# A change to a kernel

A Trainium2 kernel in Tile. Each change is traced through the code before it is run; then its result is given, and at the end why.

## The reference

~~~python
import jax, jax.numpy as jnp
from jax import lax
import numpy as np
D_MODEL = 1024
BATCH = 1
SEQ = 256
DEPTH = 2
D_MIX = D_MODEL
SB_WIDTH = D_MIX // 2
CONV_WIDTH = D_MIX - SB_WIDTH
SB_HEAD_DIM = 64
SB_HEADS = SB_WIDTH // SB_HEAD_DIM
CONV_K = 3
Q_BLOCK = 128
D_FF = 7 * D_MODEL // 2
N_EXPERTS = 8
TOP_K = 2
D_PLE = 256
N_DENSE = (DEPTH + 1) // 2
N_MOE = DEPTH // 2
D_IN_PROJ = 3 * SB_WIDTH + 3 * CONV_WIDTH
EPS = 1e-6
kernel_name = "hybrid_stickbreak_shortconv_moe_ple"
def rmsnorm(x, g):
    xf = x.astype(jnp.float32)
    y = xf * lax.rsqrt(jnp.mean(xf * xf, axis=-1, keepdims=True) + EPS)
    return (y * g.astype(jnp.float32)).astype(x.dtype)
def stick_breaking_attention(q, k, v):
    bsz, nh, s_len, dh = q.shape
    dtype = q.dtype
    qf = q.astype(jnp.float32)
    kf = k.astype(jnp.float32)
    vf = v.astype(jnp.float32)
    scale = 1.0 / np.sqrt(dh).astype(np.float32)
    n_blocks = s_len // Q_BLOCK
    q_blocks = qf.reshape(bsz, nh, n_blocks, Q_BLOCK, dh).transpose(2, 0, 1, 3, 4)
    key_pos = jnp.arange(s_len)
    def one_block(args):
        q_blk, blk_idx = args
        z = jnp.einsum('bhqd,bhkd->bhqk', q_blk, kf) * scale
        q_pos = blk_idx * Q_BLOCK + jnp.arange(Q_BLOCK)
        causal = key_pos[None, :] < q_pos[:, None]
        log_beta = jax.nn.log_sigmoid(z)
        log_one_minus = jnp.where(causal, jax.nn.log_sigmoid(-z), 0.0)
        later = lax.cumsum(log_one_minus, axis=3, reverse=True) - log_one_minus
        weights = jnp.where(causal, jnp.exp(log_beta + later), 0.0)
        return jnp.einsum('bhqk,bhkd->bhqd', weights, vf)
    out = lax.map(one_block, (q_blocks, jnp.arange(n_blocks)))
    out = out.transpose(1, 2, 0, 3, 4).reshape(bsz, nh, s_len, dh)
    return out.astype(dtype)
def causal_depthwise_conv(u, w, bias):
    ch = u.shape[-1]
    rhs = w.reshape(CONV_K, 1, ch).astype(u.dtype)
    out = lax.conv_general_dilated(
        u, rhs, window_strides=(1,), padding=[(CONV_K - 1, 0)],
        dimension_numbers=('NWC', 'WIO', 'NWC'), feature_group_count=ch)
    return out + bias.astype(u.dtype)
def swiglu(x, w1, w3, w2):
    return (jax.nn.silu(x @ w1) * (x @ w3)) @ w2
def moe_swiglu(x, router_w, w1, w3, w2):
    bsz, s_len, d = x.shape
    xt = x.reshape(bsz * s_len, d)
    logits = (xt @ router_w).astype(jnp.float32)
    top_vals, top_idx = lax.top_k(logits, TOP_K)
    gates = jax.nn.softmax(top_vals, axis=-1)
    combine = jnp.sum(jax.nn.one_hot(top_idx, N_EXPERTS, dtype=jnp.float32)
                      * gates[..., None], axis=1).astype(x.dtype)
    out = jnp.zeros_like(xt)
    for e in range(N_EXPERTS):
        out = out + combine[:, e:e + 1] * swiglu(xt, w1[e], w3[e], w2[e])
    return out.reshape(bsz, s_len, d)
def setup_inputs(seed: int = 0) -> dict:
    key = jax.random.key(seed)
    ks = jax.random.split(key, 24)
    def nrm(k, shape, scale):
        return jax.random.normal(k, shape, jnp.float32) * scale
    def gain(k, shape):
        return 1.0 + 0.02 * jax.random.normal(k, shape, jnp.float32)
    return {
        "x": nrm(ks[0], (BATCH, SEQ, D_MODEL), 1.0),
        "p": nrm(ks[1], (DEPTH, BATCH, SEQ, D_PLE), 1.0),
        "mix_norm_g": gain(ks[2], (DEPTH, D_MODEL)),
        "w_in": nrm(ks[3], (DEPTH, D_MODEL, D_IN_PROJ), D_MODEL ** -0.5),
        "q_norm_g": gain(ks[4], (DEPTH, SB_HEAD_DIM)),
        "k_norm_g": gain(ks[5], (DEPTH, SB_HEAD_DIM)),
        "conv_w": nrm(ks[6], (DEPTH, CONV_K, CONV_WIDTH), CONV_K ** -0.5),
        "conv_b": nrm(ks[7], (DEPTH, CONV_WIDTH), 0.02),
        "attn_out_g": gain(ks[8], (DEPTH, SB_WIDTH)),
        "conv_out_g": gain(ks[9], (DEPTH, CONV_WIDTH)),
        "w_o": nrm(ks[10], (DEPTH, D_MIX, D_MODEL), D_MIX ** -0.5),
        "ffn_norm_g": gain(ks[11], (DEPTH, D_MODEL)),
        "dense_w1": nrm(ks[12], (N_DENSE, D_MODEL, D_FF), D_MODEL ** -0.5),
        "dense_w3": nrm(ks[13], (N_DENSE, D_MODEL, D_FF), D_MODEL ** -0.5),
        "dense_w2": nrm(ks[14], (N_DENSE, D_FF, D_MODEL), D_FF ** -0.5),
        "router_w": nrm(ks[15], (N_MOE, D_MODEL, N_EXPERTS), D_MODEL ** -0.5),
        "moe_w1": nrm(ks[16], (N_MOE, N_EXPERTS, D_MODEL, D_FF), D_MODEL ** -0.5),
        "moe_w3": nrm(ks[17], (N_MOE, N_EXPERTS, D_MODEL, D_FF), D_MODEL ** -0.5),
        "moe_w2": nrm(ks[18], (N_MOE, N_EXPERTS, D_FF, D_MODEL), D_FF ** -0.5),
        "ple_norm_g": gain(ks[19], (DEPTH, D_MODEL)),
        "ple_gate_w": nrm(ks[20], (DEPTH, D_MODEL, D_MODEL), D_MODEL ** -0.5),
        "ple_proj_w": nrm(ks[21], (DEPTH, D_PLE, D_MODEL), D_PLE ** -0.5),
    }
def reference(x, p, mix_norm_g, w_in, q_norm_g, k_norm_g, conv_w, conv_b,
              attn_out_g, conv_out_g, w_o, ffn_norm_g, dense_w1, dense_w3, dense_w2,
              router_w, moe_w1, moe_w3, moe_w2, ple_norm_g, ple_gate_w, ple_proj_w):
    bsz, s_len, _ = x.shape
    h = x
    for i in range(DEPTH):
        a = rmsnorm(h, mix_norm_g[i])
        proj = a @ w_in[i]
        q, k, v = (proj[..., 0:SB_WIDTH],
                   proj[..., SB_WIDTH:2 * SB_WIDTH],
                   proj[..., 2 * SB_WIDTH:3 * SB_WIDTH])
        off = 3 * SB_WIDTH
        u, c_gate, b_gate = (proj[..., off:off + CONV_WIDTH],
                             proj[..., off + CONV_WIDTH:off + 2 * CONV_WIDTH],
                             proj[..., off + 2 * CONV_WIDTH:off + 3 * CONV_WIDTH])
        def heads(t):
            return t.reshape(bsz, s_len, SB_HEADS, SB_HEAD_DIM).transpose(0, 2, 1, 3)
        qh = rmsnorm(heads(q), q_norm_g[i])
        kh = rmsnorm(heads(k), k_norm_g[i])
        vh = heads(v)
        attn = stick_breaking_attention(qh, kh, vh)
        attn = attn.transpose(0, 2, 1, 3).reshape(bsz, s_len, SB_WIDTH)
        conv = b_gate * causal_depthwise_conv(c_gate * u, conv_w[i], conv_b[i])
        mixed = jnp.concatenate([rmsnorm(attn, attn_out_g[i]),
                                 rmsnorm(conv, conv_out_g[i])], axis=-1)
        h = h + mixed @ w_o[i]
        f = rmsnorm(h, ffn_norm_g[i])
        if i % 2 == 0:
            j = i // 2
            h = h + swiglu(f, dense_w1[j], dense_w3[j], dense_w2[j])
        else:
            j = i // 2
            h = h + moe_swiglu(f, router_w[j], moe_w1[j], moe_w3[j], moe_w2[j])
        gate = jax.nn.sigmoid(rmsnorm(h, ple_norm_g[i]) @ ple_gate_w[i])
        h = h + gate * (p[i] @ ple_proj_w[i])
    return h
_drawn_inputs = setup_inputs
def setup_inputs(seed=0):
    import zlib
    import numpy as np
    out = dict(_drawn_inputs(seed))
    spreads = {}
    factors = {'q_norm_g': 3.925,
     'k_norm_g': 7.594,
     'attn_out_g': 2.98,
     'conv_out_g': 2.71,
     'ple_norm_g': 29.512,
     'ffn_norm_g': 3.111}
    for name, (base, spread) in spreads.items():
        noise = np.random.default_rng([zlib.crc32(name.encode()), seed]).standard_normal(out[name].shape)
        drawn = base * np.exp(spread * noise) if base else spread * noise
        out[name] = __import__('jax').numpy.asarray(drawn.astype(out[name].dtype))
    for name, factor in factors.items():
        out[name] = (out[name] * factor).astype(out[name].dtype)
    return out
~~~

## The kernel

This version passes the check below. Parts that the changes do not touch are left out, as marked.

~~~python
from contextlib import ExitStack
import concourse.bass as bass
import concourse.tile as tile
from concourse import mybir
from concourse._compat import with_exitstack
F32 = mybir.dt.float32
BF16 = mybir.dt.bfloat16
F32R = mybir.dt.float32r
I32 = mybir.dt.int32
AF = mybir.ActivationFunctionType
ALU = mybir.AluOpType
AX = mybir.AxisListType
PSUM = bass.MemoryType.PSUM
P = 128
D = 1024
S = 256
NT = S // P
KD = D // P
NE = 8
NH = 8
DH = 64
NB = 7
AHEAD = 3
EPS = 1e-6
G_MIX, G_FFN, G_PLE = 0, 16, 32
G_ATT, G_CONV = 48, 56
C_W, C_B = 64, 88
G_Q, G_K = 96, 98
ROUTER = 100
NPAR = 164
C_ID, C_LT, C_GT, C_ONE, C_IOTA, C_E = 0, 128, 256, 384, 512, 640
NCONST = 704
@with_exitstack
def trunk(ctx: ExitStack, tc: tile.TileContext, a, out):
    nc = tc.nc
    pool = lambda name, bufs=1, **k: ctx.enter_context(tc.tile_pool(name=name, bufs=bufs, **k))
# ... lines 37 to 42 left out
    junkp = pool("junkp", 1)
    acc = pool("acc", 4, space=PSUM)
    mm = pool("mm", 2, space=PSUM)
    tp = pool("tp", 2, space=PSUM)
    par = const.tile([P, NPAR], F32, name="par")
    nc.sync.dma_start(par, a["par"])
    cst = const.tile([P, NCONST], F32, name="cst")
# ... lines 50 to 55 left out
    mhalf = const.tile([P, 8], F32, name="mhalf")
    nc.vector.memset(mhalf, -0.5)
    gqk = const.tile([P, 2], F32, name="gqk")
    nc.vector.scalar_tensor_tensor(gqk, par[:, G_Q:G_Q + 2], 0.125, par[:, G_K:G_K + 2],
                                   op0=ALU.mult, op1=ALU.mult)
    h = [state.tile([P, D], F32, name=f"h{t}") for t in range(NT)]
    def load(src, w=2048):
        raw = rawp.tile([P, w], F32, tag="raw", name="raw")
        nc.sync.dma_start(raw, src)
        return raw
    def split(raw, w=2048, pieces=1):
        wh = wp.tile([P, w], F32R, tag="wh", name="wh")
        wl = wp.tile([P, w], F32R, tag="wl", name="wl")
        n = w // pieces
        for i in range(pieces):
            cs = slice(i * n, (i + 1) * n)
            nc.scalar.copy(wh[:, cs], raw[:, cs])
            nc.vector.tensor_sub(wl[:, cs], raw[:, cs], wh[:, cs].bitcast(F32))
        return wh, wl
    plan = []
    for l in range(2):
        plan += [(a["w_in"][l, j, hf], 512 if j < 3 else S) for j in range(6) for hf in range(2)]
        plan += [(a["w_o"][l, n, i], 512) for i in range(2) for n in range(2)]
        emb = [(a["w_p"][l], D)]
        if l == 1:
            plan += emb
        for e in range(1 if l == 0 else NE):
            up = [a[n] if l == 0 else a[n][e] for n in (("d_w1", "d_w3") if l == 0 else ("m_w1", "m_w3"))]
            dn = a["d_w2"] if l == 0 else a["m_w2"][e]
            plan += [[(w[b, hf], 512) for w in up for hf in range(2)] + [(dn[b, hf], D) for hf in range(2)]
                     for b in range(NB)]
        if l == 0:
            plan += emb
        plan += [(a["w_g"][l, n, hf], 512) for n in range(2) for hf in range(2)]
    flat = []
    late = []
    for i, x in enumerate(plan):
        if isinstance(x, list):
            flat += x[:4] + late
            late = x[4:]
            if i + 1 == len(plan) or not isinstance(plan[i + 1], list):
                flat += late
                late = []
        else:
            flat.append(x)
    plan = flat
    ready = []
    used = [0]
    def prepare(upto):
        while len(ready) < min(upto, len(plan)):
            src, n = plan[len(ready)]
            w = src.shape[-1]
            ready.append([x.rearrange("p (k n) -> p k n", n=n) for x in split(load(src, w), w)])
    def weights(src=None, n=None):
        if src is not None:
            return [x.rearrange("p (k n) -> p k n", n=n) for x in split(load(src))]
        i = used[0]
        used[0] += 1
        prepare(i + AHEAD)
        w, ready[i] = ready[i], None
        return w
    def mm3(ps, lh, ll, rh, rl, start, stop):
        nc.tensor.matmul(ps, ll, rh, start=start, stop=False)
        nc.tensor.matmul(ps, lh, rl, start=False, stop=False)
        nc.tensor.matmul(ps, lh, rh, start=False, stop=stop)
    def rstd(dst, ss, n):
        ms = small.tile(list(ss.shape), F32, tag="ms", name="ms")
        nc.vector.tensor_scalar(ms, ss, 1.0 / n, EPS, op0=ALU.mult, op1=ALU.add)
        nc.gpsimd.tensor_tensor(dst, ms, mhalf[:, 0:ss.shape[-1]], op=ALU.pow)
    class TokenRstd:
        def __init__(self):
            self.ss = small.tile([P, 2, NT], F32, tag="ss", name="ss")
            self.r = None
        def part(self, n):
            for t in range(NT):
                junk = junkp.tile([P, 512], BF16, tag="junk", name="junk")
                nc.scalar.activation(junk, h[t][:, n * 512:(n + 1) * 512], AF.Square,
                                     accum_out=self.ss[:, n, t:t + 1])
        def done(self):
            nc.vector.tensor_add(self.ss[:, 0, :], self.ss[:, 0, :], self.ss[:, 1, :])
            self.r = small.tile([P, NT], F32, tag="r", name="r")
            rstd(self.r, self.ss[:, 0, :], D)
    def scaled_split(dh, dl, src, g):
        nc.scalar.activation(dh, src, AF.Identity, scale=g)
        nc.vector.scalar_tensor_tensor(dl, src, g, dh.bitcast(F32), op0=ALU.mult, op1=ALU.subtract)
    def x_tiles():
        return (xp.tile([P, KD, S], F32R, tag="xh", name="xh"),
                xp.tile([P, KD, S], F32R, tag="xl", name="xl"))
    class Transposed:
        def __init__(self, g0):
            self.g0 = g0
            self.h, self.l = x_tiles()
            self.rs = TokenRstd()
        def step(self, k, pl=tp, tag="t"):
            pt = pl.tile([P, 512], F32, tag=tag, name="pt")
            for t in range(NT):
                for kk in range(2):
                    nc.tensor.transpose(pt[:, kk * S + t * P:kk * S + (t + 1) * P],
                                        h[t][:, (k + kk) * P:(k + kk + 1) * P], ident)
            for kk in range(2):
                scaled_split(self.h[:, k + kk, :], self.l[:, k + kk, :], pt[:, kk * S:(kk + 1) * S],
                             par[:, self.g0 + k + kk:self.g0 + k + kk + 1])
        def rest(self):
            self.step(4)
            self.step(6)
            self.rs.part(0)
            self.rs.part(1)
            self.rs.done()
    def run(chunks, between=()):
        between = dict(between)
        for i, c in enumerate(chunks):
            c()
            for f in between.get(i, ()):
                f()
    def gemm_tokens(xh, xl, k0s, pss, done, srcs=None):
        chunks = []
        held = {}
        def chunk(i, t):
            if t == 0:
                held[i] = weights(*((srcs[i], 512) if srcs is not None else ()))
            if i == 0 and t == 0:
                held["ps"] = pss()
            wh, wl = held[i]
            ts = slice(t * P, (t + 1) * P)
            for k in range(4):
                kk = k0s[i] + k
                mm3(held["ps"][t], xh[:, kk, ts], xl[:, kk, ts], wh[:, k, :], wl[:, k, :],
                    start=(i == 0 and k == 0), stop=(i == len(k0s) - 1 and k == 3))
            if i == len(k0s) - 1:
                done(t, held["ps"][t])
        for i in range(len(k0s)):
            for t in range(NT):
                chunks.append(lambda i=i, t=t: chunk(i, t))
        return chunks
    def banks(name, pl=acc, tag="acc"):
        return lambda: [pl.tile([P, 512], F32, tag=tag, name=name) for _ in range(NT)]
    def mixer(l, xt, after):
        with tc.tile_pool(name="att", bufs=2) as ap, tc.tile_pool(name="att1", bufs=1) as a1:
            if l == 0:
                xh, xl = x_tiles()
                rs = TokenRstd()
                raw = rawp.tile([P, 4, 512], F32, tag="raw", name="raw")
                xr = rawp.tile([P, KD, S], F32, tag="raw", name="xr")
                wh = wp.tile([P, 4, 512], F32R, tag="wh", name="wh")
                wl = wp.tile([P, 4, 512], F32R, tag="wl", name="wl")
                ready.append((wh, wl))
                src = plan[0][0].rearrange("p (k n) -> p k n", n=512)
                for k in range(0, 4, 2):
                    nc.sync.dma_start(xr[:, k:k + 2, :], a["xT"][:, k:k + 2, :])
                    nc.sync.dma_start(raw[:, k:k + 2, :], src[:, k:k + 2, :])
                nc.sync.dma_start(xr[:, 4:8, :], a["xT"][:, 4:8, :])
                for k in range(KD):
                    scaled_split(xh[:, k, :], xl[:, k, :], xr[:, k, :], par[:, G_MIX + k:G_MIX + k + 1])
                    if k < 4:
                        nc.scalar.copy(wh[:, k, :], raw[:, k, :])
                        nc.vector.tensor_sub(wl[:, k, :], raw[:, k, :], wh[:, k, :].bitcast(F32))
            else:
                xh, xl, rs = xt.h, xt.l, xt.rs
            qk = rawp.tile([P, 2, 4, S], F32, tag="raw", name="qk")
            qT, kT = qk[:, 0], qk[:, 1]
            v = a1.tile([P, NT, 512], F32, tag="v", name="v")
            qn = {}
            def tokens_in():
                for t in range(NT):
                    nc.sync.dma_start(h[t], a["x"][t])
                rs.part(0)
                rs.part(1)
                rs.done()
                nc.sync.dma_start(cst, a["cst"])
            def qkv_done(j):
                def done(t, ps):
                    rt = rs.r[:, t:t + 1]
                    if j == 2:
                        nc.scalar.activation(v[:, t, :], ps, AF.Identity, scale=rt)
                        return
                    sq = a1.tile([P, 512], F32, tag="sq", name="sq")
                    nc.scalar.activation(sq, ps, AF.Square, scale=rt)
                    s8 = small.tile([P, NH], F32, tag="s8", name="s8")
                    nc.vector.reduce_sum(s8, sq.rearrange("p (a d) -> p a d", d=DH), axis=AX.X)
                    r8 = small.tile([P, NH], F32, tag="r8", name="r8")
                    rstd(r8, s8, DH)
                    nc.vector.tensor_scalar(r8, r8, rt, None, op0=ALU.mult)
                    n = ap.tile([P, 512], F32, tag="qn", name="qn")
                    nc.vector.tensor_mul(n.rearrange("p (a d) -> p a d", d=DH),
                                         ps.rearrange("p (a d) -> p a d", d=DH),
                                         r8.rearrange("p (a o) -> p a o", o=1).broadcast_to([P, NH, DH]))
                    qn[j, t] = n
                return done
            def head_T(j, t):
                def go():
                    pt = tp.tile([P, 512], F32, tag="t", name="pt")
                    n = qn.pop((j, t))
                    for c in range(4):
                        nc.tensor.transpose(pt[:, c * P:(c + 1) * P], n[:, c * P:(c + 1) * P], ident)
                    pv = pt.rearrange("p (c q) -> p c q", q=P)
                    if j == 0:
                        nc.vector.tensor_copy(qT[:, :, t * P:(t + 1) * P], pv)
                    else:
                        nc.scalar.activation(kT[:, :, t * P:(t + 1) * P], pv, AF.Identity, scale=gqk[:, l:l + 1])
                return go
            rbc = a1.tile([P, S], F32, tag="rbc", name="rbc")
            r2bc = a1.tile([P, S], F32, tag="r2bc", name="r2bc")
            def spread():
                rb = a1.tile([P, NT, P], F32, tag="rb", name="rb")
                prb = tp.tile([P, 512], F32, tag="t", name="prb")
                for t in range(NT):
                    nc.vector.tensor_scalar(rb[:, t, :], ones, rs.r[:, t:t + 1], None, op0=ALU.mult)
                    nc.tensor.matmul(prb[:, t * P:(t + 1) * P], rb[:, t, :], ident, start=True, stop=True)
                nc.scalar.copy(rbc, prb[:, 0:S])
                nc.scalar.activation(r2bc, prb[:, 0:S], AF.Square)
            mh, ml = x_tiles()
            sqs = [a1.tile([P, S], F32, tag=f"sqs{i}", name="sqs") for i in range(2)]
            def mixed(i, k, src):
                gcol = (G_ATT, G_CONV)[i] + l * 4 + k
                scaled_split(mh[:, i * 4 + k, :], ml[:, i * 4 + k, :], src, par[:, gcol:gcol + 1])
                if k == 0:
                    nc.scalar.activation(sqs[i], src, AF.Square)
                else:
                    sq = ap.tile([P, S], F32, tag="sqk", name="sqk")
                    nc.scalar.activation(sq, src, AF.Square)
                    nc.gpsimd.tensor_add(sqs[i], sqs[i], sq)
            mask = lt.rearrange("p (o q) -> p o q", o=1).broadcast_to([P, 2, P])
            hd = {}
            def scores(i):
                hp, hs = i // 2, slice(i % 2 * DH, (i % 2 + 1) * DH)
                z = acc.tile([P, 512], F32, tag="acc", name="z")
# ... lines 282 to 284 left out
                tt = ap.tile([P, 384], F32, tag="tt", name="tt", bufs=4)
# ... lines 286 to 288 left out
                sp = ap.tile([P, 3, P], F32, tag="sp", name="sp", bufs=3)
# ... lines 290 to 292 left out
                lb = ap.tile([P, 384], F32, tag="lb", name="lb", bufs=3)
                nc.vector.scalar_tensor_tensor(lb, zz, 0.0, tt, op0=ALU.min, op1=ALU.subtract)
                hd[i] = (sp, lb)
            def weigh(i):
                sp, lb = hd[i]
                later = acc.tile([P, 512], F32, tag="acc", name="later")
                nc.tensor.matmul(later[:, 0:384], gt, sp.rearrange("p c q -> p (c q)"), start=True, stop=False)
                nc.tensor.matmul(later[:, P:S], ones, sp[:, 2, :], start=False, stop=True)
                nc.vector.tensor_sub(lb, lb, later[:, 0:384])
                w = ap.tile([P, 3, P], F32, tag="tt", name="w", bufs=4)
                nc.scalar.activation(w.rearrange("p c q -> p (c q)"), lb, AF.Exp)
                nc.gpsimd.tensor_mul(w[:, 0:3:2, :], w[:, 0:3:2, :], mask)
                hd[i] = w
            def values(i):
                hp, hs = i // 2, slice(i % 2 * DH, (i % 2 + 1) * DH)
                w = hd.pop(i)
                if i % 2 == 0:
                    hd["po"] = tp.tile([P, 512], F32, tag="t", name="po")
                po = hd["po"]
                hc = slice(i * DH, (i + 1) * DH)
                nc.tensor.matmul(po[hs, 0:S], v[:, 0, hc], w.rearrange("p c q -> p (c q)")[:, 0:S],
                                 start=True, stop=False)
                nc.tensor.matmul(po[hs, P:S], v[:, 1, hc], w[:, 2, :], start=False, stop=True)
                if i % 2 == 1:
                    mixed(0, hp, po[:, 0:S])
            g = a1.tile([P, 4, S + 2], F32, tag="g", name="g")
            nc.vector.memset(g[:, :, 0:2], 0.0)
            held = {}
            def conv_chunk(j, c):
# ... lines 322 to 324 left out
                ps = mm.tile([P, 512], F32, tag="mm", name="pu")
# ... lines 326 to 333 left out
                else:
                    bs = a1.tile([P, S], F32, tag="bs", name="bs")
                    nc.vector.tensor_mul(bs, ps[:, 0:S], rbc)
                    cv = ap.tile([P, S], F32, tag="cv", name="cv")
# ... lines 338 to 371 left out
            def part_rstd(i):
                pss_ = tp.tile([P, 512], F32, tag="t", name="pss")
                for t in range(NT):
                    nc.tensor.matmul(pss_[:, t:t + 1], sqs[i][:, t * P:(t + 1) * P], ones[:, 0:1],
                                     start=True, stop=True)
                rm[i] = small.tile([P, NT], F32, tag=f"rm{i}", name="rm")
                rstd(rm[i], pss_[:, 0:NT], 512)
                while wait:
                    wait.pop(0)()
            def out_done(i, n):
                def done(t, ps):
                    def add():
                        hn = h[t][:, n * 512:(n + 1) * 512]
                        nc.vector.scalar_tensor_tensor(hn, ps, rm[i][:, t:t + 1], hn, op0=ALU.mult, op1=ALU.add)
                    if rm[i] is None:
                        wait.append(add)
                    else:
                        add()
                return done
            part = lambda i, n: gemm_tokens(mh, ml, (i * 4,), banks("po"), out_done(i, n))
            (c0, c1), (c2, c3), (c4, c5), (c6, c7) = part(0, 0), part(0, 1), part(1, 0), part(1, 1)
            c0(); c1()
# ... lines 394 to 398 left out
            c6()
            nxt.step(0)
            c7()
            nxt.step(2)
            return nxt
    def hidden_T(m, fp):
        pt = tp.tile([P, 512], F32, tag="t", name="pt")
        for c in range(4):
            nc.tensor.transpose(pt[:, c * P:(c + 1) * P], m[:, c * P:(c + 1) * P], ident)
        th = fp.tile([P, 4, P], F32R, tag="th", name="th")
        tl = fp.tile([P, 4, P], F32R, tag="tl", name="tl")
        pv = pt.rearrange("p (c q) -> p c q", q=P)
        nc.scalar.copy(th, pv)
        nc.vector.tensor_sub(tl, pv, th.bitcast(F32))
        return th, tl
    def dense(l, xt):
        with tc.tile_pool(name="ffn", bufs=4) as fp:
            xh, xl = xt.h, xt.l
            accs = [[None] * 2 for _ in range(NT)]
            def down(b, hf, hts):
                wh, wl = weights()
                for n in range(2):
                    ns = slice(n * 512, (n + 1) * 512)
                    for t in range(NT):
                        if accs[t][n] is None:
                            accs[t][n] = acc.tile([P, 512], F32, tag="acc", name="y")
                        th, tl = hts[t]
                        for c in range(2):
                            mm3(accs[t][n], th[:, hf * 2 + c, :], tl[:, hf * 2 + c, :],
                                wh[:, c, ns], wl[:, c, ns],
                                start=(b == 0 and hf == 0 and c == 0),
                                stop=(b == NB - 1 and hf == 1 and c == 1))
            prev = None
            for b in range(NB):
                ss = {}
                ms = {}
                def gate_done(t, ps):
                    ss[t] = fp.tile([P, 512], F32, tag="s", name="s")
                    nc.scalar.activation(ss[t], ps, AF.Silu, scale=xt.rs.r[:, t:t + 1])
                def up_done(t, ps):
                    ms[t] = fp.tile([P, 512], F32, tag="m", name="m")
                    nc.vector.scalar_tensor_tensor(ms[t], ps, xt.rs.r[:, t:t + 1], ss[t],
                                                   op0=ALU.mult, op1=ALU.mult)
                c1 = gemm_tokens(xh, xl, (0, 4), banks("p1", mm, "mm"), gate_done)
                c3 = gemm_tokens(xh, xl, (0, 4), banks("p3", mm, "mm"), up_done)
                run(c1 + c3, {0: [xt.rest]} if b == 0 else ())
                if prev is not None:
                    down(b - 1, 0, prev)
                    nxt = [hidden_T(ms[0], fp)]
                    down(b - 1, 1, prev)
                    nxt.append(hidden_T(ms[1], fp))
                    prev = nxt
                else:
                    prev = [hidden_T(ms[t], fp) for t in range(NT)]
            down(NB - 1, 0, prev)
            down(NB - 1, 1, prev)
            for n in range(2):
                for t in range(NT):
                    hn = h[t][:, n * 512:(n + 1) * 512]
                    nc.vector.tensor_add(hn, hn, accs[t][n])
    class Route:
        def __init__(self, l):
            self.l = l
            self.rs = TokenRstd()
            self.hh = rawp.tile([P, NT, D], F32R, tag="raw", name="hh")
            self.hl = rawp.tile([P, NT, D], F32R, tag="raw", name="hl")
            self.hT = xp.tile([P, KD, S], F32, tag="xh", name="hT")
            self.lg = [mm.tile([P, 512], F32, tag="mm", name="plg") for _ in range(NT)]
            self.rg = const.tile([P, KD, NE], F32, tag="rg", name="rg")
# ... lines 468 to 470 left out
            self.bits = const.tile([P, 2, P], BF16, tag="bits", name="bits")
            nc.vector.tensor_copy(self.bits[:, 0, :], lt)
            nc.vector.tensor_copy(self.bits[:, 1, :], ones)
        def half(self, n, t):
            pt = tp.tile([P, 4, P], F32, tag="t", name="pt")
            for k in range(4):
                nc.tensor.transpose(pt[:, k, :], h[t][:, (n * 4 + k) * P:(n * 4 + k + 1) * P], ident)
            ts = slice(t * P, (t + 1) * P)
            nc.scalar.copy(self.hT[:, n * 4:n * 4 + 2, ts], pt[:, 0:2, :])
            nc.vector.tensor_copy(self.hT[:, n * 4 + 2:n * 4 + 4, ts], pt[:, 2:4, :])
        def step(self, k):
            self.half(0, k // 2)
        def logits(self, n, t):
            for k in range(n * 4, n * 4 + 4):
                nc.tensor.matmul(self.lg[t][:, 0:NE], self.hT[:, k, t * P:(t + 1) * P], self.rg[:, k, :],
                                 start=(k == 0), stop=(k == KD - 1))
        def parts(self, n):
            cs = slice(n * 512, (n + 1) * 512)
            for t in range(NT):
                nc.scalar.copy(self.hh[:, t, cs], h[t][:, cs])
                nc.vector.tensor_sub(self.hl[:, t, cs], h[t][:, cs], self.hh[:, t, cs].bitcast(F32))
        def choose(self, fill, mp, rp):
            self.mp, self.rp = mp, rp
            sh4 = [P, NT, NE, NE]
            lg = rp.tile([P, NT, NE], F32, tag="lg", name="lg")
            for t in range(NT):
                nc.vector.tensor_copy(lg[:, t, :], self.lg[t][:, 0:NE])
            own = lg.rearrange("p t (e o) -> p t e o", o=1).broadcast_to(sh4)
            oth = lg.rearrange("p t (o f) -> p t o f", o=1).broadcast_to(sh4)
            big = rp.tile(sh4, F32, tag="big", name="big")
            eq = rp.tile(sh4, F32, tag="eq", name="eq")
            nc.vector.tensor_tensor(eq, oth, own, op=ALU.is_equal)
            nc.vector.tensor_tensor(big, oth, own, op=ALU.is_gt)
            eqf = eq.rearrange("p t e f -> p t (e f)")
            nc.vector.tensor_mul(eqf, eqf, cst[:, C_E:C_E + 64].rearrange("p (o x) -> p o x", o=1)
                                 .broadcast_to([P, NT, 64]))
            nc.vector.tensor_add(big, big, eq)
            rank = rp.tile([P, NT, NE], F32, tag="rank", name="rank")
            nc.vector.reduce_sum(rank, big, axis=AX.X)
            sel = mp.tile([P, NT, NE], F32, tag="sel", name="sel")
            selb = rp.tile([P, NT, NE], BF16, tag="selb", name="selb")
            nc.vector.tensor_single_scalar(selb, rank, 1.5, op=ALU.is_lt)
            nc.vector.tensor_single_scalar(sel, rank, 1.5, op=ALU.is_lt)
            pp = tp.tile([P, 512], F32, tag="t", name="ppos")
            ltb, oneb = self.bits[:, 0, :], self.bits[:, 1, :]
            fill[0]()
            nc.tensor.matmul(pp[:, 0:8], ltb, selb[:, 0, :], start=True, stop=True)
            nc.tensor.matmul(pp[:, 8:16], ltb, selb[:, 1, :], start=True, stop=False)
            nc.tensor.matmul(pp[:, 8:16], oneb, selb[:, 0, :], start=False, stop=True)
            nc.tensor.matmul(pp[:, 16:24], oneb, selb[:, 0, :], start=True, stop=False)
            nc.tensor.matmul(pp[:, 16:24], oneb, selb[:, 1, :], start=False, stop=True)
            pos = mp.tile([P, NT, NE], F32, tag="pos", name="pos")
            nc.vector.tensor_copy(pos.rearrange("p t e -> p (t e)"), pp[:, 0:16])
            self.sel, self.pos, self.lgs, self.cnts = sel, pos, lg, pp
            fill[1]()
        def gates(self):
            mp, rp, r, lg = self.mp, self.rp, self.rs.r, self.lgs
            bc = lambda c: c.rearrange("p (t o) -> p t o", o=1).broadcast_to([P, NT, NE])
            self.r = mp.tile([P, NT], F32, tag="rk", name="rk")
            nc.vector.tensor_copy(self.r, r)
            nc.vector.tensor_mul(lg, lg, bc(r))
            top = rp.tile([P, NT], F32, tag="top", name="top")
            nc.vector.reduce_max(top, lg, axis=AX.X)
            gate = mp.tile([P, NT, NE], F32, tag="gate", name="gate")
            nc.vector.tensor_sub(gate, lg, bc(top))
            nc.scalar.activation(gate, gate, AF.Exp)
            nc.vector.tensor_mul(gate, gate, self.sel)
            den = rp.tile([P, NT], F32, tag="den", name="den")
            nc.vector.reduce_sum(den, gate, axis=AX.X)
            nc.vector.reciprocal(den, den)
            nc.vector.tensor_mul(gate, gate, bc(den))
            cmax = rp.tile([P, 1], F32, tag="cmax", name="cmax")
            nc.vector.reduce_max(cmax, self.cnts[:, 16:24], axis=AX.X)
            self.cnt = mp.tile([P, 1], I32, tag="cnt", name="cnt")
            nc.vector.tensor_copy(self.cnt, cmax)
            self.gate = gate
    class Gather:
        def __init__(self, rt, pos, es, mp):
            self.rt, self.n, self.mp = rt, len(es), mp
            self.sl = mp.tile([P, NT, self.n, P], F32R, tag="sl", name="sl")
            for t in range(NT):
                for i, e in enumerate(es):
                    nc.vector.tensor_scalar(self.sl[:, t, i, :], iota, pos[:, t, e], rt.sel[:, t, e],
                                            op0=ALU.is_equal, op1=ALU.mult)
            self.h, self.l = x_tiles()
        def step(self, k):
            w = self.n * P
            pt = tp.tile([P, 512], F32, tag="t", name="pg")
            for kk in range(2):
                i = 0
                for t in range(NT):
                    for src in (self.rt.hl, self.rt.hh):
                        nc.tensor.matmul(pt[:, kk * S:kk * S + w], src[:, t, (k + kk) * P:(k + kk + 1) * P],
                                         self.sl[:, t, :, :].rearrange("p i s -> p (i s)"),
                                         start=(i == 0), stop=(i == 2 * NT - 1))
                        i += 1
            for kk in range(2):
                gc = G_FFN + self.rt.l * 8 + k + kk
                scaled_split(self.h[:, k + kk, 0:w], self.l[:, k + kk, 0:w], pt[:, kk * S:kk * S + w],
                             par[:, gc:gc + 1])
        def slots(self, i):
            pt = tp.tile([P, 512], F32, tag="t", name="psl")
            sl = [self.sl[:, t, i, :].bitcast(F32) for t in range(NT)]
            for t in range(NT):
                nc.tensor.transpose(pt[:, t * P:(t + 1) * P], sl[t], ident)
            for t in range(NT):
                nc.tensor.matmul(pt[:, S:S + 1], sl[t], self.rt.r[:, t:t + 1], start=(t == 0), stop=(t == NT - 1))
            slT = self.mp.tile([P, S], F32R, tag="slT", name="slT")
            rk = self.mp.tile([P, 1], F32, tag="rslot", name="rslot")
            nc.vector.tensor_copy(rk, pt[:, S:S + 1])
            nc.vector.tensor_copy(slT, pt[:, 0:S])
            return slT, rk
    def expert_up(ws, b, g, i, rk, fp):
        ts = slice(i * P, (i + 1) * P)
        st = {}
        def chunk(j, hf):
            if hf == 0:
                st[j] = mm.tile([P, 512], F32, tag="mm", name="pe")
            wh, wl = weights(*((ws[j](b, hf), 512) if ws else ()))
            for k in range(4):
                kk = hf * 4 + k
                mm3(st[j], g.h[:, kk, ts], g.l[:, kk, ts], wh[:, k, :], wl[:, k, :],
                    start=(kk == 0), stop=(kk == KD - 1))
            if hf == 1:
                if j == 0:
                    st["s"] = fp.tile([P, 512], F32, tag="s", name="s")
                    nc.scalar.activation(st["s"], st[0], AF.Silu, scale=rk())
                else:
                    st["m"] = fp.tile([P, 512], F32, tag="m", name="m")
                    nc.vector.scalar_tensor_tensor(st["m"], st[1], rk(), st["s"], op0=ALU.mult, op1=ALU.mult)
        return [lambda j=j, hf=hf: chunk(j, hf) for j in range(2) for hf in range(2)], st
    def expert_down(w2, b, ht, ys):
        def chunk(hf):
            if b == 0 and hf == 0:
                ys.extend(acc.tile([P, 512], F32, tag="acc", name="y") for _ in range(2))
            th, tl = ht
            wh, wl = weights(*((w2(b, hf), D) if w2 else ()))
            for n in range(2):
                ns = slice(n * 512, (n + 1) * 512)
                for c in range(2):
                    mm3(ys[n], th[:, hf * 2 + c, :], tl[:, hf * 2 + c, :], wh[:, c, ns], wl[:, c, ns],
                        start=(b == 0 and hf == 0 and c == 0), stop=(b == NB - 1 and hf == 1 and c == 1))
        return [lambda: chunk(0), lambda: chunk(1)]
    def y_split(ys, y, n):
        if not y:
            t = rawp.tile([P, 2, D], F32R, tag="raw", name="y")
            y.extend((t[:, 0], t[:, 1]))
        ns = slice(n * 512, (n + 1) * 512)
        nc.scalar.copy(y[0][:, ns], ys[n])
        nc.vector.tensor_sub(y[1][:, ns], ys[n], y[0][:, ns].bitcast(F32))
    def combine(y, slT, gcol, n):
        ns = slice(n * 512, (n + 1) * 512)
        for t in range(NT):
            pc = tp.tile([P, 512], F32, tag="t", name="pc")
            nc.tensor.matmul(pc, slT[:, t * P:(t + 1) * P], y[1][:, ns], start=True, stop=False)
            nc.tensor.matmul(pc, slT[:, t * P:(t + 1) * P], y[0][:, ns], start=False, stop=True)
            nc.vector.scalar_tensor_tensor(h[t][:, ns], pc, gcol(t), h[t][:, ns], op0=ALU.mult, op1=ALU.add)
    class Moe:
        def __init__(self, rt, m1, mp):
            self.rt, self.m1, self.mp = rt, m1, mp
        def pair(self, p):
            return Gather(self.rt, self.rt.pos, [slice(e, e + 1) for e in (2 * p, 2 * p + 1)], self.mp)
        def route(self, fill):
            mp, rt = self.mp, self.rt
            rt.logits(0, 0)
            rt.logits(0, 1)
            rt.half(1, 0)
            rt.half(1, 1)
            rt.logits(1, 0)
            rt.logits(1, 1)
            rt.parts(1)
            rt.choose(fill[0:2], self.m1, self.m1)
            g = self.pair(0)
            fill[2]()
            g.step(0)
            g.step(2)
            fill[3]()
            g.step(4)
            g.step(6)
            rt.rs.part(0)
            rt.rs.part(1)
            rt.rs.done()
            rt.gates()
            return g
        def main(self, first):
            mp, rt = self.mp, self.rt
            col = lambda e: slice(e, e + 1)
            g = {0: first}
            ys = {e: [] for e in range(NE)}
            yp = {e: [] for e in range(NE)}
            ht = None
            sT = {}
            for e in range(NE):
                gcol = lambda t, e=e - 1: rt.gate[:, t, col(e)]
                for b in range(NB):
                    up, st = expert_up(None, b, g[e // 2], e % 2, lambda: sT[e][1], mp)
                    pe_, pb = (e, b - 1) if b else (e - 1, NB - 1)
                    dn = expert_down(None, pb, ht, ys[pe_]) if pe_ >= 0 else ()
                    up[0]()
                    if b == 0:
                        sT[e] = g[e // 2].slots(e % 2)
                    up[1]()
                    if b == 1 and e:
                        combine(yp[e - 1], sT[e - 1][0], gcol, 0)
                    up[2]()
                    if b == 1 and e:
                        combine(yp[e - 1], sT[e - 1][0], gcol, 1)
                    up[3]()
                    if e % 2 == 1 and e < NE - 1:
                        if b == 2:
                            g[e // 2 + 1] = self.pair(e // 2 + 1)
                        if 3 <= b < 7:
                            g[e // 2 + 1].step((b - 3) * 2)
                    if dn:
                        dn[0]()
                    ht = hidden_T(st["m"], mp)
                    if dn:
                        dn[1]()
                        if pb == NB - 1:
                            y_split(ys[pe_], yp[pe_], 0)
                            y_split(ys[pe_], yp[pe_], 1)
            e = NE - 1
            dn = expert_down(None, NB - 1, ht, ys[e])
            run(dn)
            for n in range(2):
                y_split(ys[e], yp[e], n)
                combine(yp[e], sT[e][0], lambda t: rt.gate[:, t, col(e)], n)
        def over(self):
            rt, mp = self.rt, self.mp
            pos2 = self.m1.tile([P, NT, NE], F32, tag="pos2", name="pos2")
            nc.vector.tensor_single_scalar(pos2, rt.pos, float(-P), op=ALU.add)
            with tc.For_i(0, NE, 1) as e:
                ce = bass.ds(e, 1)
                g = Gather(rt, pos2, [ce], mp)
                for k in range(0, KD, 2):
                    g.step(k)
                slT, rk = g.slots(0)
                ys, y = [], []
                w = lambda name: (lambda b, hf: a[name][ce, b, hf].rearrange("o p n -> (o p) n"))
                for b in range(NB):
                    up, st = expert_up([w("m_w1"), w("m_w3")], b, g, 0, lambda: rk, mp)
                    run(up)
                    run(expert_down(w("m_w2"), b, hidden_T(st["m"], mp), ys))
                for n in range(2):
                    y_split(ys, y, n)
                    combine(y, slT, lambda t: rt.gate[:, t, ce], n)
    def embedding(l, pp_):
        pp = pp_.tile([P, NT, D], F32, tag="pp", name="pp")
        st = {}
        def go(t, n):
            if not st:
                raw = load(a["pT"][l].rearrange("p k s -> p (k s)"), 2 * S)
                st["p"] = [pp_.tile([P, 2, S], F32R, tag=n, name=n) for n in ("ph", "pl")]
                ph, pl = [x.rearrange("p k s -> p (k s)") for x in st["p"]]
                nc.scalar.copy(ph, raw)
                nc.vector.tensor_sub(pl, raw, ph.bitcast(F32))
                st["w"] = weights()
            ph, pl = st["p"]
            wh, wl = st["w"]
            ts = slice(t * P, (t + 1) * P)
            ns = slice(n * 512, (n + 1) * 512)
            ps = acc.tile([P, 512], F32, tag="acc", name="ppp")
            for k in range(2):
                mm3(ps, ph[:, k, ts], pl[:, k, ts], wh[:, k, ns], wl[:, k, ns], start=(k == 0), stop=(k == 1))
            nc.scalar.copy(pp[:, t, ns], ps)
        return [lambda t=t, n=n: go(t, n) for t in range(NT) for n in range(2)], pp
    def gated_embedding(l, pp, xt, p2, nxt=None, src=None):
        def done(n):
            def f(t, ps):
                for c in range(2):
                    cs = slice(n * 512 + c * S, n * 512 + (c + 1) * S)
                    sg = p2.tile([P, S], F32, tag="sg", name="sg")
                    nc.scalar.activation(sg, ps[:, c * S:(c + 1) * S], AF.Sigmoid, scale=xt.rs.r[:, t:t + 1])
                    nc.vector.tensor_mul(sg, sg, pp[:, t, cs])
                    if l == 0:
                        nc.vector.tensor_add(h[t][:, cs], h[t][:, cs], sg)
                    else:
                        nc.vector.tensor_add(sg, sg, h[t][:, cs])
                        nc.sync.dma_start(out[t][:, cs], sg)
            return f
        c = []
        for n in range(2):
            c += gemm_tokens(xt.h, xt.l, (0, 4), banks("pgate"), done(n), None if src is None else [src[n, 0], src[n, 1]])
        between = {0: [xt.rest]}
        res = {}
        if nxt is not None:
            def make():
                res["x"] = nxt()
                res["x"].step(0)
            between[6] = [make]
            between[7] = [lambda: res["x"].step(2)]
        run(c, between)
        return res.get("x")
    with tc.manual_schedule(engines={mybir.EngineType.PE}):
        ffn = mixer(0, None, lambda: Transposed(G_FFN))
        dense(0, ffn)
        with tc.tile_pool(name="ple", bufs=1) as pp_, tc.tile_pool(name="ple2", bufs=4) as p2:
# ... lines 768 to 770 left out
            xt = Transposed(G_PLE)
            xt.step(0)
            prep[2]()
            xt.step(2)
            prep[3]()
            mix = gated_embedding(0, pp, xt, p2, lambda: Transposed(G_MIX + 8))
        rt = mixer(1, mix, lambda: Route(1))
        rt.parts(0)
        with tc.tile_pool(name="moe1", bufs=1) as m1, tc.tile_pool(name="moe2", bufs=2) as mp, \
                tc.tile_pool(name="ple2", bufs=4) as p2:
            prep, pp = embedding(1, m1)
            moe = Moe(rt, m1, mp)
            first = moe.route(prep)
            with tc.manual_schedule(engines={mybir.EngineType.Activation, mybir.EngineType.DVE}):
                moe.main(first)
            def last(src=None):
                xt = Transposed(G_PLE + 8)
                xt.step(0)
                xt.step(2)
                gated_embedding(1, pp, xt, p2, None, src)
            n = nc.values_load(rt.cnt[0:1, 0:1], min_val=0, max_val=S)
            last()
# ... lines 793 to 795 left out
def _layout(inp):
# ... lines 797 to 799 left out
    def rows(w, kb, nb):
        lead = w.shape[:-2]
        k, n = w.shape[-2:]
        w = w.reshape(*lead, k // (kb * P), kb, P, n // nb, nb)
        i = len(lead)
        w = w.transpose(*range(i), i + 3, i, i + 2, i + 1, i + 4)
        return c(w.reshape(*lead, n // nb, k // (kb * P), P, kb * nb))
    def down(w):
        lead = w.shape[:-2]
        w = w.reshape(*lead, NB, 2, 2, P, D)
        i = len(lead)
        return c(w.transpose(*range(i), i, i + 1, i + 3, i + 2, i + 4).reshape(*lead, NB, 2, P, 2 * D))
    w_in = np.empty((2, 6, 2, P, 2048), np.float32)
    w_in[:, 0:3] = rows(f["w_in"][:, :, 0:1536], 4, 512)
    w_in[:, 3:6] = rows(f["w_in"][:, :, 1536:], 8, 256).reshape(2, 3, 2, P, 2048)
    par = np.empty((P, NPAR), np.float32)
    col = lambda g, n: g.reshape(2, n, P).transpose(2, 0, 1).reshape(P, 2 * n)
    par[:, G_MIX:G_MIX + 16] = col(f["mix_norm_g"], 8)
    par[:, G_FFN:G_FFN + 16] = col(f["ffn_norm_g"], 8)
# ... lines 819 to 827 left out
    cst = np.zeros((P, NCONST), np.float32)
    cst[:, C_ID:C_ID + P] = i[:, None] == i[None]
    cst[:, C_LT:C_LT + P] = i[:, None] < i[None]
    cst[:, C_GT:C_GT + P] = i[:, None] > i[None]
    cst[:, C_ONE:C_ONE + P] = 1.0
    cst[:, C_IOTA:C_IOTA + P] = i[None]
    e = np.arange(NE)
    cst[:, C_E:C_E + 64] = (e[None, :] < e[:, None]).reshape(1, 64)
    return {
        "x": c(f["x"].reshape(NT, P, D)),
# ... lines 838 to 849 left out
        "m_w3": rows(f["moe_w3"][0], 4, 512),
        "m_w2": down(f["moe_w2"][0]),
    }
def kernel(**inputs):
# ... lines 854 to 858 left out
    aps = {n: nc.dram_tensor(n, v.shape, mybir.dt.from_np(v.dtype), kind="ExternalInput").ap()
           for n, v in arrays.items()}
    out = nc.dram_tensor("out", (NT, P, D), F32, kind="ExternalOutput").ap()
# ... lines 862 to 866 left out
~~~

## The check

Each version is built for the chip and then run in the instruction-level simulator with its race detector on. The run must end, and the outputs must be finite and agree with the reference within bounds. A version can fail by a data race, a semaphore race, a deadlock, NaN or inf, wrong values, a read of memory that it has not written, or a refusal by the build. The simulator fills memory that was never written with NaN and refuses most reads of bytes that still belong to an earlier tile. Tile gives a tile its slot at its first write; tiles of one tag take their slots in the order in which the code first writes them, while other ready work may be reordered; a deadlock over slots is found when the kernel is built.

## Change 1, to the kernel above

~~~diff
--- before.py
+++ after.py
@@ -101,11 +101,12 @@
     plan = flat
     ready = []
     used = [0]
+    pieces = [4]
     def prepare(upto):
         while len(ready) < min(upto, len(plan)):
             src, n = plan[len(ready)]
             w = src.shape[-1]
-            ready.append([x.rearrange("p (k n) -> p k n", n=n) for x in split(load(src, w), w)])
+            ready.append([x.rearrange("p (k n) -> p k n", n=n) for x in split(load(src, w), w, pieces[0])])
     def weights(src=None, n=None):
         if src is not None:
             return [x.rearrange("p (k n) -> p k n", n=n) for x in split(load(src))]
@@ -514,6 +515,7 @@
             pp = tp.tile([P, 512], F32, tag="t", name="ppos")
             ltb, oneb = self.bits[:, 0, :], self.bits[:, 1, :]
             fill[0]()
+            fill[1]()
             nc.tensor.matmul(pp[:, 0:8], ltb, selb[:, 0, :], start=True, stop=True)
             nc.tensor.matmul(pp[:, 8:16], ltb, selb[:, 1, :], start=True, stop=False)
             nc.tensor.matmul(pp[:, 8:16], oneb, selb[:, 0, :], start=False, stop=True)
@@ -522,7 +524,7 @@
             pos = mp.tile([P, NT, NE], F32, tag="pos", name="pos")
             nc.vector.tensor_copy(pos.rearrange("p t e -> p (t e)"), pp[:, 0:16])
             self.sel, self.pos, self.lgs, self.cnts = sel, pos, lg, pp
-            fill[1]()
+            fill[2]()
         def gates(self):
             mp, rp, r, lg = self.mp, self.rp, self.rs.r, self.lgs
             bc = lambda c: c.rearrange("p (t o) -> p t o", o=1).broadcast_to([P, NT, NE])
@@ -553,9 +555,9 @@
                     nc.vector.tensor_scalar(self.sl[:, t, i, :], iota, pos[:, t, e], rt.sel[:, t, e],
                                             op0=ALU.is_equal, op1=ALU.mult)
             self.h, self.l = x_tiles()
-        def step(self, k):
+        def step(self, k, pl=tp, tag="t"):
             w = self.n * P
-            pt = tp.tile([P, 512], F32, tag="t", name="pg")
+            pt = pl.tile([P, 512], F32, tag=tag, name="pg")
             for kk in range(2):
                 i = 0
                 for t in range(NT):
@@ -603,7 +605,7 @@
         def chunk(hf):
             if b == 0 and hf == 0:
                 ys.extend(acc.tile([P, 512], F32, tag="acc", name="y") for _ in range(2))
-            th, tl = ht
+            th, tl = ht()
             wh, wl = weights(*((w2(b, hf), D) if w2 else ()))
             for n in range(2):
                 ns = slice(n * 512, (n + 1) * 512)
@@ -639,14 +641,13 @@
             rt.logits(1, 0)
             rt.logits(1, 1)
             rt.parts(1)
-            rt.choose(fill[0:2], self.m1, self.m1)
+            rt.choose(fill, self.m1, self.m1)
             g = self.pair(0)
-            fill[2]()
             g.step(0)
             g.step(2)
+            g.step(4, acc, "acc")
+            g.step(6, acc, "acc")
             fill[3]()
-            g.step(4)
-            g.step(6)
             rt.rs.part(0)
             rt.rs.part(1)
             rt.rs.done()
@@ -656,18 +657,20 @@
             mp, rt = self.mp, self.rt
             col = lambda e: slice(e, e + 1)
             g = {0: first}
+            sT = {0: first.slots(0)}
             ys = {e: [] for e in range(NE)}
             yp = {e: [] for e in range(NE)}
             ht = None
-            sT = {}
             for e in range(NE):
                 gcol = lambda t, e=e - 1: rt.gate[:, t, col(e)]
                 for b in range(NB):
                     up, st = expert_up(None, b, g[e // 2], e % 2, lambda: sT[e][1], mp)
                     pe_, pb = (e, b - 1) if b else (e - 1, NB - 1)
-                    dn = expert_down(None, pb, ht, ys[pe_]) if pe_ >= 0 else ()
+                    dn = expert_down(None, pb, lambda: ht, ys[pe_]) if pe_ >= 0 else ()
                     up[0]()
-                    if b == 0:
+                    if (e, b) == (0, 1):
+                        ht = hidden_T(ht, mp)
+                    if b == 0 and e:
                         sT[e] = g[e // 2].slots(e % 2)
                     up[1]()
                     if b == 1 and e:
@@ -683,14 +686,14 @@
                             g[e // 2 + 1].step((b - 3) * 2)
                     if dn:
                         dn[0]()
-                    ht = hidden_T(st["m"], mp)
+                    ht = hidden_T(st["m"], mp) if dn else st["m"]
                     if dn:
                         dn[1]()
                         if pb == NB - 1:
                             y_split(ys[pe_], yp[pe_], 0)
                             y_split(ys[pe_], yp[pe_], 1)
             e = NE - 1
-            dn = expert_down(None, NB - 1, ht, ys[e])
+            dn = expert_down(None, NB - 1, lambda: ht, ys[e])
             run(dn)
             for n in range(2):
                 y_split(ys[e], yp[e], n)
@@ -710,7 +713,8 @@
                 for b in range(NB):
                     up, st = expert_up([w("m_w1"), w("m_w3")], b, g, 0, lambda: rk, mp)
                     run(up)
-                    run(expert_down(w("m_w2"), b, hidden_T(st["m"], mp), ys))
+                    ht = hidden_T(st["m"], mp)
+                    run(expert_down(w("m_w2"), b, lambda: ht, ys))
                 for n in range(2):
                     y_split(ys, y, n)
                     combine(y, slT, lambda t: rt.gate[:, t, ce], n)
@@ -781,6 +785,7 @@
             prep, pp = embedding(1, m1)
             moe = Moe(rt, m1, mp)
             first = moe.route(prep)
+            pieces[0] = 2
             with tc.manual_schedule(engines={mybir.EngineType.Activation, mybir.EngineType.DVE}):
                 moe.main(first)
             def last(src=None):
~~~

### Trace

1. The hunks, in order:
   - `pieces = [4]`: `prepare` splits each streamed weight in `pieces[0]` column slices (tags raw, wh, wl).
   - `choose`: `fill[1]()` moves before the position matmuls, and `fill[2]()` is called at its end (tags acc, t).
   - `Gather.step(self, k, pl=tp, tag="t")`: the PSUM pool becomes selectable.
   - `expert_down`: `th, tl = ht` becomes `th, tl = ht()`, inside `chunk`.
   - `route`: passes the whole `fill` list, puts steps 4 and 6 in acc, and calls `fill[3]` after them.
   - `main`: `first.slots(0)` moves before the loop, the first `hidden_T` is deferred to (e, b) = (0, 1), and `expert_down` gets `lambda: ht`.
   - `over`: a local `ht` and a lambda.
   - `pieces[0] = 2` before `moe.main`.

2. Does a four-piece split cover each weight? `w` is the source's last dimension. `_layout` gives 4*512, 8*256 or 2*1024, so 2048 for w_in, m_w3 and the down weights shown. With pieces 4, n = 512 and the slices are 0:512, 512:1024, 1024:1536 and 1536:2048. With pieces 2 they are 0:1024 and 1024:2048. `nc.scalar.copy(wh[:, cs], raw[:, cs])` and the subtraction write every column before a matmul reads it. The layer 0 first weight is pushed to `ready` by `mixer` and does not pass here. Operands remain SBUF on ScalarE and VectorE. The pool depths lie in left-out lines; the tile count does not grow.

3. Are all four embedding quarters still made once? `choose` now runs fill 0, 1 and 2, and `route` runs `fill[3]()`, so (t, n) = (0,0), (0,1), (1,0), (1,1) each occur once. `st` is empty only in the first, which also takes the one plan entry through `weights()`. The plan for l == 1 places `emb` before the expert weights, and `moe.main` takes the latter, so the order of consumption matches.

4. PSUM in `route`: `pp` (name ppos) keeps a tag t slot until `gates` reads `self.cnts[:, 16:24]`. tp has 2 slots, so steps 0 and 2 pass in turn through the other. The acc writes in order are fill 0, 1, 2, step 4, step 6, fill 3: six tiles over four slots. Step 6 is the fifth and needs fill 0's tile released, which is done by `nc.scalar.copy(pp[:, t, ns], ps)`; that copy needs nothing later on PE. The acc tile is [P, 512] F32, one 2 KiB bank, and step 4 fills columns 0:256 and 256:512 with w = 2*128. Two accumulation groups share the bank, but the kk = 0 group ends before the kk = 1 group starts; the Trainium skill's PSUM page says the second `first_mm` clears only bits, not data, so the first sums stay. No loop of waits appears here.

5. Does early `first.slots(0)` read something unmade? It reads `self.rt.r`, made by `nc.vector.tensor_copy(self.r, r)` in `gates`, which `route` calls before returning. `sl` is written in the Gather constructor. Its tp tile can take a slot once steps 0 and 2 or `cnts` are drained; none of those reads waits on `main`. The loop's call is guarded by `if b == 0 and e`, so `sT[0]` is made once and is present when `lambda: sT[e][1]` is called in up[1].

6. The deferred transpose: at (0, 0), `pe_` = -1, so dn = () and `ht = st["m"]`, a raw [P, 512] tile. At (0, 1), after `up[0]()`, `ht = hidden_T(ht, mp)` makes it a (th, tl) pair. The next `m` is written only in up[3] and mp has 2 buffers, so the old m survives. `dn[0]()` then calls `ht()` and obtains block 0's pair. Correct for the first half.

7. What does `dn[1]()` obtain? The closure is `lambda: ht`, bound to the variable of `main`, not to its value, and `chunk` evaluates `ht()` anew on each call. The order of the body is:
   `dn[0]()`
   `ht = hidden_T(st["m"], mp) if dn else st["m"]`
   `dn[1]()`
   At (0, 1) dn was built with pb = 0. dn[0] multiplies hidden chunks 0 and 1 of block 0 with w2(0, hf 0). Then `ht` becomes block 1's pair. dn[1] takes `th[:, hf * 2 + c, :]`, chunks 2 and 3 of block 1, and multiplies them with w2(0, hf 1), since the weight stream still advances in plan order. Before the change `th, tl = ht` read a parameter fixed when `expert_down` was called, so both halves used block 0.

8. Follow the trips.
   - Middle, (3, 4): pb = 3; first half is block 3, second half is block 4's hidden times block 3's weights.
   - Boundary, (1, 0): pe_ = 0, pb = 6; dn[1] adds expert 1's block 0 hidden, for other tokens' slots, into expert 0's `ys[0]`. Then `y_split` and `combine` scatter that into `h`.
   - Last, after the loop: `run(dn)` has no reassignment between chunks, so only expert 7's block 6 is right in both halves.
   Thus 55 of 56 block down projections have their second half wrong.

9. Could this misread hang or read stale bytes instead? The new th and tl are fully written by `nc.scalar.copy(th, pv)` and `nc.vector.tensor_sub(tl, pv, ...)` before dn[1]'s matmuls, and Tile orders that dependency. PE's order is up, dn[0], transposes, dn[1]; the ScalarE copy waits on transposes already ahead of dn[1]. The weight splits ahead of that copy in ScalarE order belong to entries requested by dn[0], earlier than the transposes. Old th is released after dn[0], so slots only free sooner. Values are finite: gates, Silu and weights are ordinary numbers, and `start`/`stop` flags are unchanged.

10. `over`: `ht = hidden_T(st["m"], mp)` followed by `run(expert_down(..., lambda: ht, ys))` runs both chunks before `ht` changes. Correct; the fault is in `main` alone.

11. Weighing: the late-bound `lambda: ht` is certain on every schedule and needs no timing. It replaces about half of each expert's output by unrelated products. MoE output enters `h`, then the final norm and gate, so the error is of the order of the MoE contribution itself, far beyond rounding. No race, hang or unwritten read was found ahead of it. Left-out lines (pool sizes, the `over` call) do not alter the binding. The forecast is finite but wrong values.

Verdict before the run: it gives wrong values (chance of passing: 3 in 100).

### Result

The version gave wrong values.

~~~text
output 0 (1, 256, 1024): relative error 5.722e-01 (under 2e-2 is asked for); farthest at (0, 111, 578): 15.518625259399414 for -14.815119743347168
~~~

## Trying a fix

Step 7 found the fault. The relative error of 5.722e-01 against 2e-2 in output 0, with 15.5186 for -14.8151 at (0, 111, 578), fits `dn[1]()` using the next block's hidden pair. The pair must stay bound until `dn[1]()` has run.

~~~diff
--- before.py
+++ after.py
@@ -687,5 +687,5 @@
                     if dn:
                         dn[0]()
-                    ht = hidden_T(st["m"], mp) if dn else st["m"]
+                    fresh = hidden_T(st["m"], mp) if dn else st["m"]
                     if dn:
                         dn[1]()
@@ -693,4 +693,5 @@
                             y_split(ys[pe_], yp[pe_], 0)
                             y_split(ys[pe_], yp[pe_], 1)
+                    ht = fresh
             e = NE - 1
             dn = expert_down(None, NB - 1, lambda: ht, ys[e])
~~~

Both halves now read one block's pair, while the deferred first transpose still reaches `dn[0]()` at (0, 1). The old `th` and `tl` live beside the new ones until `dn[1]()`, two tiles per tag in the two-buffer pool `mp`, as before the change. No instruction or slot is added. The failing run finished, so a hidden deadlock is unlikely; a smaller value error masked by this one remains the main risk. Chance of passing: 93 in 100.

The patched version passed the check.

The run confirms that publishing the new pair only after `dn[1]()` cures the wrong values; the patched version was not run on a chip. The new transpose still stands between the two halves, so the patch adds no wait and gives up no part of the change. `over` rebinds its `ht` only after both chunks and needs no mend. The moved fills and the `acc` steps passed only together with the rest, so no run tested them alone.

## Why change 1 failed

The rule that decides is Python's late binding, seen in the code: a lambda over `ht` reads whatever `main` has last assigned, at each call. The generated instructions themselves name the wrong tiles, so a chip would compute the same wrong products (not run). In the kernel before the change, `ht` was a parameter evaluated when `expert_down` was called, which protected both halves.

The trace in hindsight. The forecast of finite but wrong values was right, and step 7 decided it. Recounted, 8 experts of 7 blocks give 56 projections, and 55 run inside the loop, as step 8 says. The result settles step 9's doubt, since the run ended with finite values. The patched version keeps the moved fills, the acc steps and the early `first.slots(0)`, and it passes, so steps 3 to 6 hold in the simulator. Step 2 rested partly on the left-out parts of `_layout` and pool depths.

To carry over. When a value argument becomes a lambda over a variable that is rebound, list every call of the lambda and every rebinding between those calls; two chunks of one product must resolve to the same value.
